# Raw-Bass single-layer kernel for the hybrid differential / MoBA attention block, with fp16 hi/lo split matmuls and hand-written semaphores

A Trainium2 kernel in raw Bass, reviewed for correctness before it was run.

## The reference

~~~python
import math
import jax, jax.numpy as jnp
from jax import lax
import numpy as np
D_MODEL = 1024
BATCH = 1
SEQ = 512
DEPTH = 1
DIFF_HEADS = 4
DIFF_QK_DIM = 64
DIFF_V_DIM = 2 * DIFF_QK_DIM
DIFF_WIDTH = DIFF_HEADS * DIFF_V_DIM
MOBA_HEADS = 8
MOBA_HEAD_DIM = 64
MOBA_WIDTH = MOBA_HEADS * MOBA_HEAD_DIM
MOBA_BLOCK = 256
MOBA_TOPK = 3
MOBA_Q_CHUNK = 16
MIX_WIDTH = DIFF_WIDTH + MOBA_WIDTH
IN_WIDTH = 4 * DIFF_WIDTH + 4 * MOBA_WIDTH
N_BUCKETS = 32
MAX_DISTANCE = 128
N_BIAS_HEADS = DIFF_HEADS + MOBA_HEADS
Q_BLOCK = 128
NORM_EPS = 1e-6
SUBLN_EPS = 1e-5
NEG = -1e30
kernel_name = "hymba_diff_moba_hybrid"
def rmsnorm(x, g, eps=NORM_EPS):
    xf = x.astype(jnp.float32)
    ms = jnp.mean(xf * xf, axis=-1, keepdims=True)
    return (xf * lax.rsqrt(ms + eps) * g.astype(jnp.float32)).astype(x.dtype)
def rel_bucket(dist):
    n = jnp.maximum(dist, 0)
    max_exact = N_BUCKETS // 2
    nf = jnp.maximum(n, 1).astype(jnp.float32)
    large = max_exact + (jnp.log(nf / max_exact) / math.log(MAX_DISTANCE / max_exact)
                         * (N_BUCKETS - max_exact)).astype(jnp.int32)
    large = jnp.minimum(large, N_BUCKETS - 1)
    return jnp.where(n < max_exact, n, large)
def diff_attention(q, k, v, lam, lambda_init, subln_g, bias_tab):
    B, H, S = q.shape[0], q.shape[1], q.shape[2]
    scale = DIFF_QK_DIM ** -0.5
    nqb = S // Q_BLOCK
    q_blocks = jnp.moveaxis(q.reshape(B, H, nqb, Q_BLOCK, 2, DIFF_QK_DIM), 2, 0)
    k_pos = jnp.arange(S)
    def one_block(args):
        qb, blk = args
        q_pos = blk * Q_BLOCK + jnp.arange(Q_BLOCK)
        dist = q_pos[:, None] - k_pos[None, :]
        bias = jnp.moveaxis(bias_tab[rel_bucket(dist)], -1, 0)
        logits = jnp.einsum('bhqcd,bhkcd->bhcqk', qb, k).astype(jnp.float32) * scale
        logits = logits + bias[None, :, None].astype(jnp.float32)
        logits = jnp.where(dist >= 0, logits, -jnp.inf)
        p = jax.nn.softmax(logits, axis=-1)
        w = p[:, :, 0] - lam * p[:, :, 1]
        return jnp.einsum('bhqk,bhkd->bhqd', w.astype(v.dtype), v)
    out = lax.map(one_block, (q_blocks, jnp.arange(nqb)))
    out = jnp.moveaxis(out, 0, 2).reshape(B, H, S, DIFF_V_DIM)
    return rmsnorm(out, subln_g, SUBLN_EPS) * (1.0 - lambda_init)
def moba_attention(q, k, v, bias_tab):
    B, H, S, D = q.shape
    scale = D ** -0.5
    nb = -(-S // MOBA_BLOCK)
    pad = nb * MOBA_BLOCK - S
    kp = jnp.pad(k, ((0, 0), (0, 0), (0, pad), (0, 0)))
    vp = jnp.pad(v, ((0, 0), (0, 0), (0, pad), (0, 0)))
    kb = kp.reshape(B, H, nb, MOBA_BLOCK, D)
    vb = vp.reshape(B, H, nb, MOBA_BLOCK, D)
    k_mean = jnp.mean(kb.astype(jnp.float32), axis=3)
    top = max(1, min(MOBA_TOPK, nb - 1))
    bias_flat = bias_tab.T.reshape(-1)
    head_off = (jnp.arange(H) * N_BUCKETS)[None, :, None, None, None]
    nc = S // MOBA_Q_CHUNK
    q_chunks = jnp.moveaxis(q.reshape(B, H, nc, MOBA_Q_CHUNK, D), 2, 0)
    gather_blocks = jax.vmap(jax.vmap(lambda blocks, idx: blocks[idx]))
    blk_off = jnp.arange(MOBA_BLOCK)
    def one_chunk(args):
        qb, ci = args
        t0 = ci * MOBA_Q_CHUNK
        q_pos = t0 + jnp.arange(MOBA_Q_CHUNK)
        cur = t0 // MOBA_BLOCK
        gate = jnp.einsum('bhqd,bhnd->bhqn', qb.astype(jnp.float32), k_mean)
        gate = jnp.where(jnp.arange(nb) < cur, gate, NEG)
        _, idx = lax.top_k(gate, top)
        valid = idx < cur
        k_sel = gather_blocks(kb, idx)
        v_sel = gather_blocks(vb, idx)
        k_sel_pos = idx[..., None] * MOBA_BLOCK + blk_off
        s_sel = jnp.einsum('bhqd,bhqtkd->bhqtk', qb, k_sel).astype(jnp.float32) * scale
        dist_sel = q_pos[:, None, None] - k_sel_pos
        s_sel = s_sel + bias_flat[head_off + rel_bucket(dist_sel)].astype(jnp.float32)
        s_sel = jnp.where(valid[..., None], s_sel, -jnp.inf)
        s_sel = s_sel.reshape(B, H, MOBA_Q_CHUNK, top * MOBA_BLOCK)
        k_own = lax.dynamic_slice_in_dim(kb, cur, 1, axis=2)[:, :, 0]
        v_own = lax.dynamic_slice_in_dim(vb, cur, 1, axis=2)[:, :, 0]
        dist_own = q_pos[:, None] - (cur * MOBA_BLOCK + blk_off)[None, :]
        bias_own = jnp.moveaxis(bias_tab[rel_bucket(dist_own)], -1, 0)
        s_own = jnp.einsum('bhqd,bhkd->bhqk', qb, k_own).astype(jnp.float32) * scale
        s_own = s_own + bias_own[None].astype(jnp.float32)
        s_own = jnp.where(dist_own >= 0, s_own, -jnp.inf)
        p = jax.nn.softmax(jnp.concatenate([s_sel, s_own], axis=-1), axis=-1)
        p_sel = p[..., :top * MOBA_BLOCK].reshape(B, H, MOBA_Q_CHUNK, top, MOBA_BLOCK)
        p_own = p[..., top * MOBA_BLOCK:]
        return (jnp.einsum('bhqtk,bhqtkd->bhqd', p_sel.astype(v.dtype), v_sel)
                + jnp.einsum('bhqk,bhkd->bhqd', p_own.astype(v.dtype), v_own))
    out = lax.map(one_chunk, (q_chunks, jnp.arange(nc)))
    return jnp.moveaxis(out, 0, 2).reshape(B, H, S, D)
def setup_inputs(seed: int = 0) -> dict:
    key = jax.random.key(seed)
    ks = jax.random.split(key, 8)
    x = jax.random.normal(ks[0], (BATCH, SEQ, D_MODEL), jnp.float32)
    norm_pre_g = 1.0 + 0.02 * jax.random.normal(ks[1], (DEPTH, D_MODEL), jnp.float32)
    w_in = jax.random.normal(ks[2], (DEPTH, D_MODEL, IN_WIDTH), jnp.float32) * D_MODEL ** -0.5
    diff_lambda = 0.1 * jax.random.normal(ks[3], (DEPTH, 4, DIFF_QK_DIM), jnp.float32)
    diff_subln_g = 1.0 + 0.02 * jax.random.normal(ks[4], (DEPTH, DIFF_V_DIM), jnp.float32)
    w_out = jax.random.normal(ks[5], (DEPTH, MIX_WIDTH, D_MODEL), jnp.float32) * MIX_WIDTH ** -0.5
    norm_post_g = 1.0 + 0.02 * jax.random.normal(ks[6], (DEPTH, D_MODEL), jnp.float32)
    rel_bias = 0.2 * jax.random.normal(ks[7], (N_BUCKETS, N_BIAS_HEADS), jnp.float32)
    return {"x": x, "norm_pre_g": norm_pre_g, "w_in": w_in, "diff_lambda": diff_lambda,
            "diff_subln_g": diff_subln_g, "w_out": w_out, "norm_post_g": norm_post_g,
            "rel_bias": rel_bias}
def reference(x, norm_pre_g, w_in, diff_lambda, diff_subln_g, w_out, norm_post_g, rel_bias):
    B, S, _ = x.shape
    splits = [DIFF_WIDTH, 2 * DIFF_WIDTH, 3 * DIFF_WIDTH, 4 * DIFF_WIDTH,
              4 * DIFF_WIDTH + MOBA_WIDTH, 4 * DIFF_WIDTH + 2 * MOBA_WIDTH,
              4 * DIFF_WIDTH + 3 * MOBA_WIDTH]
    bias_diff = rel_bias[:, :DIFF_HEADS]
    bias_moba = rel_bias[:, DIFF_HEADS:]
    for layer in range(DEPTH):
        h = rmsnorm(x, norm_pre_g[layer])
        u = jnp.einsum('bsd,de->bse', h, w_in[layer])
        dq, dk, dv, dg, mq, mk, mv, mg = jnp.split(u, splits, axis=-1)
        lambda_init = 0.8 - 0.6 * math.exp(-0.3 * layer)
        lp = diff_lambda[layer].astype(jnp.float32)
        lam = jnp.exp(jnp.sum(lp[0] * lp[1])) - jnp.exp(jnp.sum(lp[2] * lp[3])) + lambda_init
        to_qk = lambda t: jnp.transpose(t.reshape(B, S, DIFF_HEADS, 2, DIFF_QK_DIM), (0, 2, 1, 3, 4))
        dvh = jnp.transpose(dv.reshape(B, S, DIFF_HEADS, DIFF_V_DIM), (0, 2, 1, 3))
        a_out = diff_attention(to_qk(dq), to_qk(dk), dvh, lam, lambda_init,
                               diff_subln_g[layer], bias_diff)
        a_out = jnp.transpose(a_out, (0, 2, 1, 3)).reshape(B, S, DIFF_WIDTH) * jax.nn.silu(dg)
        to_h = lambda t: jnp.transpose(t.reshape(B, S, MOBA_HEADS, MOBA_HEAD_DIM), (0, 2, 1, 3))
        b_out = moba_attention(to_h(mq), to_h(mk), to_h(mv), bias_moba)
        b_out = jnp.transpose(b_out, (0, 2, 1, 3)).reshape(B, S, MOBA_WIDTH) * jax.nn.silu(mg)
        y = jnp.einsum('bse,ed->bsd', jnp.concatenate([a_out, b_out], axis=-1), w_out[layer])
        x = x + rmsnorm(y, norm_post_g[layer])
    return x
_drawn_inputs = setup_inputs
def setup_inputs(seed=0):
    import zlib
    import numpy as np
    out = dict(_drawn_inputs(seed))
    spreads = {}
    factors = {'diff_lambda': 8.0, 'diff_subln_g': 4.119, 'norm_post_g': 3.88}
    for name, (base, spread) in spreads.items():
        noise = np.random.default_rng([zlib.crc32(name.encode()), seed]).standard_normal(out[name].shape)
        drawn = base * np.exp(spread * noise) if base else spread * noise
        out[name] = __import__('jax').numpy.asarray(drawn.astype(out[name].dtype))
    for name, factor in factors.items():
        out[name] = (out[name] * factor).astype(out[name].dtype)
    return out
~~~

## The kernel

A first version; none has passed the check yet.

The kernel computes the whole layer on one core: pre-norm, input projection, differential attention, MoBA attention (plain causal attention at this length), gating, output projection, post-norm and residual. Matmul operands are split into fp16 high and low parts, and three products per pair recover near-fp32 accuracy. Attention steps run in a software pipeline of slots, and projection quarters fill the TensorE gaps. Every cross-engine dependency, and every same-engine one outside TensorE, is carried by a named counting semaphore, and large buffers are shared between phases to fit SBUF.

~~~python
import math
from contextlib import ExitStack
import concourse.bass as bass
from concourse import mybir
def bass_hymba_diff_moba_layer(
    nc: bass.Bass,
    x: bass.AP,
    norm_pre_g: bass.AP,
    w_in: bass.AP,
    diff_lambda: bass.AP,
    diff_subln_g: bass.AP,
    w_out: bass.AP,
    norm_post_g: bass.AP,
    rel_bias: bass.AP,
    out: bass.AP,
):
    fp32 = mybir.dt.float32
    fp16 = mybir.dt.float16
    ALU = mybir.AluOpType
    ACT = mybir.ActivationFunctionType
    P = 128
    SEQ, DM = x.shape[1], x.shape[2]
    TILES = SEQ // P
    KT = DM // P
    WIDTH = SEQ
    DH = 64
    CHUNKS = WIDTH // P
    DIFF_HEADS = 4
    HEADS = rel_bias.shape[1]
    BUCKETS = rel_bias.shape[0]
    MAX_DISTANCE = 128
    NORM_EPS, SUBLN_EPS = 1e-6, 1e-5
    LAMBDA_INIT = 0.8 - 0.6 * math.exp(-0.3 * 0)
    MASKED = -3e38
    W_SCALE = 64.0
    Q_SCALE = DH ** -0.5 / W_SCALE
    U_SCALE = 1.0 / W_SCALE
    GATE_SCALE = 2.0 * W_SCALE
    D = WIDTH
    GROUPS = [("v", 0, 2 * D), ("q", 0, 0), ("k", 0, D), ("g", 0, 3 * D),
              ("v", 1, 6 * D), ("k", 1, 5 * D), ("q", 1, 4 * D), ("g", 1, 7 * D)]
    IN_UNITS = len(GROUPS) * TILES
    Y_UNITS = 2 * TILES
    UNITS = IN_UNITS + Y_UNITS
    QUARTERS = 4 * (len(GROUPS) + 2)
    DOWN = list(range(TILES - 1, -1, -1))
    def unit_of(u):
        if u >= IN_UNITS:
            y = u - IN_UNITS
            return "y", y % 2, DOWN[y // 2], len(GROUPS) + y % 2
        kind, region, _ = GROUPS[u // TILES]
        i = u % TILES
        return kind, region, DOWN[i] if kind == "g" else i, u // TILES
    UNIT = {unit_of(u)[:3]: u for u in range(UNITS)}
    STEPS = [(r, t, c) for r in range(2) for t in DOWN for c in range(CHUNKS)]
    NSTEP = len(STEPS)
    SLOTS = NSTEP + 2
    HALF = NSTEP // 2
    FILL = []
    for j in range(SLOTS):
        if j < HALF:
            u = 3 * TILES + j
            FILL.append(([(u, 0), (u, 1)], [(u, 2), (u, 3)]))
        elif j < NSTEP:
            u, q = 3 * TILES + HALF + (j - HALF) // 2, 2 * (j % 2)
            FILL.append(([(u, q)], [(u, q + 1)]))
        else:
            u = 3 * TILES + HALF + HALF // 2 + j - NSTEP
            FILL.append(([(u, 0), (u, 1)], [(u, 2), (u, 3)]))
    FILL_END = [[u for part in FILL[j] for u, q in part if q == 3] for j in range(SLOTS)]
    LAST_UNITS = list(range(UNITS - 2, UNITS))
    SPLIT_AHEAD = 4
    SPLIT_IN_SLOT = [[3 * TILES + SPLIT_AHEAD + j] if 3 * TILES + SPLIT_AHEAD + j < QUARTERS else []
                     for j in range(SLOTS)]
    AT_SLOT = {DOWN[i]: HALF + 4 * (i + 1) + 3 for i in range(TILES - 1)}
    AT_SLOT[0] = SLOTS - 1
    POST_SLOT = {STEPS[i][:2]: i + 2 for i in range(NSTEP) if i % 4 == 3}
    PT_ORDER = [("x", 0), ("x", 2)]
    for j in range(SLOTS):
        if 1 <= j <= NSTEP:
            PT_ORDER.append(("p", j - 1))
        PT_ORDER += [("a", t) for t in DOWN if AT_SLOT[t] == j]
    PT_USE = {k: n for n, k in enumerate(PT_ORDER)}
    X_USES = 2
    def pt_use(*key):
        return PT_USE[key] - X_USES
    x_v = x[0].rearrange("(t p) d -> t p d", p=P)
    out_v = out[0].rearrange("(t p) d -> t p d", p=P)
    w_in_v = w_in[0].rearrange("(k p) n -> p k n", p=P)
    w_out_v = w_out[0].rearrange("(k p) n -> p k n", p=P)
    ROW = SEQ + P
    bias_rows = nc.dram_tensor("bias_rows", (HEADS, ROW), fp32, kind="Internal")
    strip_view = bass.AP(tensor=bias_rows, offset=0, ap=[[1, P], [ROW, HEADS], [1, SEQ]])
    def first_distance(b):
        exact = BUCKETS // 2
        if b <= exact:
            return b
        return next(n for n in range(exact, SEQ + 1)
                    if n == SEQ or min(exact + int(math.log(n / exact) / math.log(MAX_DISTANCE / exact)
                                                   * (BUCKETS - exact)), BUCKETS - 1) >= b)
    ctx = ExitStack()
    with ctx:
        def sb(name, shape, dt=fp32):
            return ctx.enter_context(nc.sbuf_tensor(name, shape, dt))
        def sem(name):
            return ctx.enter_context(nc.semaphore(name))
        arena = sb("arena", [P, 4 * DM])
        x_sb = arena[:, :].rearrange("p (t d) -> p t d", t=TILES)
        neglog = arena[:, 0:2 * DM].rearrange("p (b m n) -> p b m n", b=2, m=2)
        probs = arena[:, 2 * DM:4 * DM].rearrange("p (b m n) -> p b m n", b=2, m=2)
        area = sb("area", [P, 4 * DM])
        ht = area[:, :].bitcast(fp16).rearrange("p (h k s) -> p h k s", h=2, k=KT)
        at = area[:, 0:2 * DM].bitcast(fp16).rearrange("p (b h e s) -> p b h e s", b=2, h=2, e=KT)
        y_sb = area[:, 2 * DM:4 * DM].rearrange("p (b d) -> p b d", b=2)
        stage = sb("stage", [P, 4, 2 * WIDTH])
        w_hi = sb("w_hi", [P, 3, KT, WIDTH], fp16)
        w_lo = sb("w_lo", [P, 3, KT, WIDTH], fp16)
        q_hi = sb("q_hi", [P, 2 * CHUNKS, SEQ], fp16)
        q_lo = sb("q_lo", [P, 2 * CHUNKS, SEQ], fp16)
        k_hi = sb("k_hi", [P, 2 * CHUNKS, SEQ], fp16)
        k_lo = sb("k_lo", [P, 2 * CHUNKS, SEQ], fp16)
        v_hi = sb("v_hi", [P, TILES, 2 * WIDTH], fp16)
        v_lo = sb("v_lo", [P, TILES, 2 * WIDTH], fp16)
        gates = sb("gates", [P, 2, TILES, WIDTH])
        strips = sb("strips", [P, HEADS, SEQ])
        pt_hi = sb("pt_hi", [P, 2, 2, SEQ], fp16)
        pt_lo = sb("pt_lo", [P, 2, 2, SEQ], fp16)
        g_row = sb("g_row", [P, DM])
        subln = sb("subln", [P, 2 * DH])
        tanh_sb = sb("tanh_sb", [P, 2, WIDTH])
        heads_out = sb("heads_out", [P, WIDTH])
        junk = sb("junk", [P, DM], fp16)
        ident = sb("ident", [P, P])
        negmax = sb("negmax", [P, NSTEP, 2])
        sums = sb("sums", [P, NSTEP, 2])
        rsums = sb("rsums", [P, NSTEP, 2])
        ratio = sb("ratio", [P, HALF])
        lam_in = sb("lam_in", [P, 4, DH])
        lam_junk = sb("lam_junk", [P, 2, DH])
        lam_dot = sb("lam_dot", [P, 2])
        lam_exp = sb("lam_exp", [P, 2])
        neglam = sb("neglam", [P, 1])
        minus_half = sb("minus_half", [P, 4])
        x_sq = sb("x_sq", [P, TILES])
        x_ms = sb("x_ms", [P, TILES])
        x_rstd = sb("x_rstd", [P, TILES])
        sub_sq = sb("sub_sq", [P, TILES, DIFF_HEADS])
        sub_ms = sb("sub_ms", [P, TILES, DIFF_HEADS])
        sub_rstd = sb("sub_rstd", [P, TILES, DIFF_HEADS])
        y_sq = sb("y_sq", [P, TILES, 2])
        y_sum = sb("y_sum", [P, TILES])
        y_ms = sb("y_ms", [P, TILES])
        y_rstd = sb("y_rstd", [P, TILES])
        row_sb = tanh_sb[0:HEADS, :, :].rearrange("p b n -> p (b n)")[:, 0:ROW]
        rel_t = tanh_sb[0:HEADS, :, :].rearrange("p b n -> p (b n)")[:, ROW:ROW + BUCKETS]
        unit_ps = ctx.enter_context(nc.psum_tensor("unit_ps", [P, 2, 512], fp32))
        score_ps = ctx.enter_context(nc.psum_tensor("score_ps", [P, 2, 512], fp32))
        pt_ps = ctx.enter_context(nc.psum_tensor("pt_ps", [P, 2, 512], fp32))
        o_ps = ctx.enter_context(nc.psum_tensor("o_ps", [P, 2, 512], fp32))
        xt_banks = [pt_ps, score_ps]
        x_loaded = [sem(f"x_loaded{t}") for t in range(TILES)]
        gpre_loaded = sem("gpre_loaded")
        gpost_loaded = sem("gpost_loaded")
        small_loaded = sem("small_loaded")
        rel_loaded = sem("rel_loaded")
        rows_stored = sem("rows_stored")
        strips_loaded = sem("strips_loaded")
        w_loaded = [sem(f"w_loaded{i}") for i in range(4)]
        xres_loaded = sem("xres_loaded")
        stored = [sem(f"stored{i}") for i in range(2)]
        split_hi = sem("split_hi")
        split_lo = sem("split_lo")
        consts_ready = sem("consts_ready")
        ident_zero = sem("ident_zero")
        x_squared = sem("x_squared")
        x_mean = sem("x_mean")
        x_rstd_ready = sem("x_rstd_ready")
        xs_ready = sem("xs_ready")
        ht_hi_ready = sem("ht_hi_ready")
        ht_ready = sem("ht_ready")
        unit_done = sem("unit_done")
        unit_read = sem("unit_read")
        unit_freed = sem("unit_freed")
        row_built = sem("row_built")
        row_masked = sem("row_masked")
        lam_dots = sem("lam_dots")
        lam_exps = sem("lam_exps")
        lam_ready = sem("lam_ready")
        score_ready = sem("score_ready")
        logits_ready = sem("logits_ready")
        exp_done = sem("exp_done")
        rsum_ready = sem("rsum_ready")
        ratio_ready = sem("ratio_ready")
        combined = sem("combined")
        pt_ready = sem("pt_ready")
        pt_read = sem("pt_read")
        pt_freed = sem("pt_freed")
        values_done = sem("values_done")
        o_freed = sem("o_freed")
        sub_squared = sem("sub_squared")
        sub_mean = sem("sub_mean")
        sub_rstd_ready = sem("sub_rstd_ready")
        sub_scaled = sem("sub_scaled")
        gate_subln = sem("gate_subln")
        diff_gated = sem("diff_gated")
        gated = sem("gated")
        y_copied = sem("y_copied")
        y_squared = sem("y_squared")
        y_summed = sem("y_summed")
        y_mean = sem("y_mean")
        y_rstd_ready = sem("y_rstd_ready")
        y_scaled = sem("y_scaled")
        y_ready = sem("y_ready")
        block = ctx.enter_context(nc.Block())
        @block.sync
        def _(sp):
            def load_quarter(n):
                if n >= 4:
                    sp.wait_ge(split_lo, n - 3)
                g, k = n // 4, 2 * (n % 4)
                if g < len(GROUPS):
                    col = GROUPS[g][2]
                    src = w_in_v[:, k:k + 2, col:col + WIDTH]
                else:
                    col = (g - len(GROUPS)) * WIDTH
                    src = w_out_v[:, k:k + 2, col:col + WIDTH]
                sp.dma_start(stage[:, n % 4, :].rearrange("p (k n) -> p k n", k=2), src)\
                    .then_inc(w_loaded[n % 4], 16)
            sp.dma_start(x_sb[:, 0, :], x_v[0]).then_inc(x_loaded[0], 16)
            load_quarter(0)
            load_quarter(1)
            for t in range(1, TILES):
                sp.dma_start(x_sb[:, t, :], x_v[t]).then_inc(x_loaded[t], 16)
                if t < 3:
                    load_quarter(t + 1)
            for n in range(4, 8):
                load_quarter(n)
            sp.wait_ge(row_built, 1)
            sp.dma_start(bias_rows.ap(), row_sb).then_inc(rows_stored, 16)
            load_quarter(8)
            sp.wait_ge(rows_stored, 16)
            sp.dma_start(strips[:, :, :], strip_view).then_inc(strips_loaded, 16)
            sp.wait_ge(xs_ready, TILES)
            sp.dma_start(g_row[:, :], norm_post_g[0].partition_broadcast(P)).then_inc(gpost_loaded, 16)
            for n in range(9, QUARTERS):
                load_quarter(n)
            sp.wait_ge(split_lo, QUARTERS)
            sp.dma_start(stage[:, :, :], x[0].rearrange("(t p) d -> p t d", p=P)).then_inc(xres_loaded, 16)
            for i, t in enumerate(DOWN):
                sp.wait_ge(y_ready, i + 1)
                sp.dma_start(out_v[t], y_sb[:, t % 2, :]).then_inc(stored[t % 2], 16)
            for i in range(2):
                sp.wait_ge(stored[i], 16 * (TILES // 2))
        @block.gpsimd
        def _(pool):
            nc.gpsimd.memset(ident[:, :], 0.0).then_inc(ident_zero, 1)
            nc.gpsimd.memset(minus_half[:, :], -0.5).then_inc(consts_ready, 1)
            pool.wait_ge(ident_zero, 1)
            nc.gpsimd.affine_select(out=ident[:, :], in_=ident[:, :], compare_op=ALU.not_equal, fill=1.0,
                                    base=0, pattern=[[-1, P]], channel_multiplier=1).then_inc(consts_ready, 1)
            pool.wait_ge(consts_ready, 2)
            for t in range(TILES):
                pool.wait_ge(x_squared, t + 1)
                nc.gpsimd.tensor_scalar(x_ms[:, t:t + 1], x_sq[:, t:t + 1], 1.0 / DM, NORM_EPS,
                                        ALU.mult, ALU.add).then_inc(x_mean, 1)
                pool.wait_ge(x_mean, t + 1)
                nc.gpsimd.tensor_tensor(x_rstd[:, t:t + 1], x_ms[:, t:t + 1], minus_half[:, 0:1],
                                        ALU.pow).then_inc(x_rstd_ready, 1)
            nc.gpsimd.memset(row_sb[:, 0:P - 1], MASKED).then_inc(row_masked, 1)
            pool.wait_ge(rel_loaded, 16)
            for b in range(BUCKETS):
                lo = first_distance(b)
                hi = first_distance(b + 1) if b + 1 < BUCKETS else SEQ + 1
                last = nc.gpsimd.tensor_copy(row_sb[:, P - 1 + lo:P - 1 + hi],
                                             rel_t[:, b:b + 1].to_broadcast([HEADS, hi - lo]))
                if b == BUCKETS - 1:
                    last.then_inc(row_built, 1)
            pool.wait_ge(small_loaded, 32)
            for t in DOWN:
                pool.wait_ge(unit_freed, UNIT["g", 0, t] + 1)
                g = gates[:, 0, t, :].rearrange("p (h d) -> p h d", h=DIFF_HEADS)
                nc.gpsimd.tensor_tensor(g, g, subln[:, :].unsqueeze(1).to_broadcast([P, DIFF_HEADS, 2 * DH]),
                                        ALU.mult).then_inc(gate_subln, 1)
            keep = (1.0 - LAMBDA_INIT) ** 2
            for i, t in enumerate(DOWN):
                pool.wait_ge(sub_squared, DIFF_HEADS * (i + 1))
                nc.gpsimd.tensor_scalar(sub_ms[:, t, :], sub_sq[:, t, :], 1.0 / (2 * DH * keep),
                                        SUBLN_EPS / keep, ALU.mult, ALU.add).then_inc(sub_mean, 1)
                pool.wait_ge(sub_mean, i + 1)
                nc.gpsimd.tensor_tensor(sub_rstd[:, t, :], sub_ms[:, t, :], minus_half[:, :],
                                        ALU.pow).then_inc(sub_rstd_ready, 1)
            for i, t in enumerate(DOWN):
                pool.wait_ge(y_squared, 2 * (i + 1))
                nc.gpsimd.tensor_tensor(y_sum[:, t:t + 1], y_sq[:, t, 0:1], y_sq[:, t, 1:2],
                                        ALU.add).then_inc(y_summed, 1)
                pool.wait_ge(y_summed, i + 1)
                nc.gpsimd.tensor_scalar(y_ms[:, t:t + 1], y_sum[:, t:t + 1], 1.0 / DM,
                                        NORM_EPS * W_SCALE ** 2, ALU.mult, ALU.add).then_inc(y_mean, 1)
                pool.wait_ge(y_mean, i + 1)
                nc.gpsimd.tensor_tensor(y_rstd[:, t:t + 1], y_ms[:, t:t + 1], minus_half[:, 0:1],
                                        ALU.pow).then_inc(y_rstd_ready, 1)
        @block.tensor
        def _(pe):
            def x_transposes(t):
                pe.wait_ge(xs_ready, t + 1)
                if t >= 2:
                    pe.wait_ge(ht_ready, t - 1)
                for k in range(KT):
                    last = nc.tensor.transpose(xt_banks[t % 2][:, k // 4, (k % 4) * P:(k % 4 + 1) * P],
                                               x_sb[:, t, k * P:(k + 1) * P], ident[:, :])
                last.then_inc(pt_ready if t % 2 == 0 else score_ready, 1)
            def unit_quarter(u, q):
                kind, half, i, g = unit_of(u)
                bank = unit_ps[:, u % 2, :]
                if q == 0:
                    if u >= IN_UNITS + 2:
                        pe.wait_ge(y_copied, u - 1 - IN_UNITS)
                    elif u >= 2:
                        pe.wait_ge(unit_freed, u - 1)
                    if kind == "y":
                        pe.wait_ge(pt_freed, pt_use("a", i) + 1)
                    else:
                        pe.wait_ge(ht_ready, i + 1 if kind in "vg" else TILES)
                pe.wait_ge(split_lo, 4 * g + q + 1)
                for k in (2 * q, 2 * q + 1):
                    wh, wl = w_hi[:, g % 3, k, :], w_lo[:, g % 3, k, :]
                    if kind in "qk":
                        cols = slice(i * P, (i + 1) * P)
                        terms = [(wh[:, cols], ht[:, 0, k, :]), (wh[:, cols], ht[:, 1, k, :]),
                                 (wl[:, cols], ht[:, 0, k, :])]
                    elif kind == "y":
                        ah, al = at[:, i % 2, 0, k, :], at[:, i % 2, 1, k, :]
                        terms = [(ah, wh), (ah, wl), (al, wh)]
                    else:
                        rows = slice(i * P, (i + 1) * P)
                        hh, hl = ht[:, 0, k, rows], ht[:, 1, k, rows]
                        terms = [(hh, wh), (hh, wl), (hl, wh)]
                    for n, (a, b) in enumerate(terms):
                        last = nc.tensor.matmul(bank, a, b, start=(k == 0 and n == 0),
                                                stop=(k == KT - 1 and n == 2))
                if q == 3:
                    last.then_inc(unit_done, 1)
            def scores(i):
                r, t, c = STEPS[i]
                ch, n = r * CHUNKS + c, (t + 1) * P
                pe.wait_ge(unit_freed, max(UNIT["q", r, c], UNIT["k", r, c]) + 1)
                if i >= 1:
                    pe.wait_ge(logits_ready, 2 * i)
                rows = slice(t * P, (t + 1) * P)
                for n_term, (qs, ks) in enumerate(((q_hi, k_hi), (q_hi, k_lo), (q_lo, k_hi))):
                    for m in range(2):
                        part = slice(m * DH, (m + 1) * DH)
                        last = nc.tensor.matmul(score_ps[:, m, 0:n], qs[part, ch, rows], ks[part, ch, 0:n],
                                                start=(n_term == 0), stop=(n_term == 2))
                last.then_inc(score_ready, 1)
            def p_transposes(i):
                r, t, c = STEPS[i]
                if r == 0:
                    pe.wait_ge(combined, i + 1)
                else:
                    pe.wait_ge(exp_done, 2 * (i + 1))
                if pt_use("p", i):
                    pe.wait_ge(pt_freed, pt_use("p", i))
                for m in range(1 + r):
                    for k in range(t + 1):
                        cols = slice(k * P, (k + 1) * P)
                        last = nc.tensor.transpose(pt_ps[:, m, cols], probs[:, i % 2, m, cols], ident[:, :])
                last.then_inc(pt_ready, 1)
            def values(i):
                r, t, c = STEPS[i]
                o = i // 4
                if i % 4 == 0 and o >= 2:
                    pe.wait_ge(o_freed, o - 1)
                pe.wait_ge(unit_freed, UNIT["v", r, t] + 1)
                pe.wait_ge(pt_freed, pt_use("p", i) + 1)
                width = 2 * DH // (1 + r)
                for m in range(1 + r):
                    col = c * P + m * width
                    src = slice(r * WIDTH + col, r * WIDTH + col + width)
                    for k in range(t + 1):
                        ks = slice(k * P, (k + 1) * P)
                        ph, pl = pt_hi[:, i % 2, m, ks], pt_lo[:, i % 2, m, ks]
                        for n, (a, b) in enumerate(((ph, v_hi), (ph, v_lo), (pl, v_hi))):
                            last = nc.tensor.matmul(o_ps[:, o % 2, col:col + width], a, b[:, k, src],
                                                    start=(k == 0 and n == 0), stop=(k == t and n == 2))
                last.then_inc(values_done, 1)
            def a_transposes(t):
                pe.wait_ge(gated, TILES - t)
                pe.wait_ge(pt_freed, pt_use("a", t))
                for e in range(KT):
                    last = nc.tensor.transpose(pt_ps[:, e // 4, (e % 4) * P:(e % 4 + 1) * P],
                                               gates[:, e // 4, t, (e % 4) * P:(e % 4 + 1) * P], ident[:, :])
                last.then_inc(pt_ready, 1)
            pe.wait_ge(consts_ready, 2)
            x_transposes(0)
            x_transposes(1)
            for u in range(3 * TILES):
                for q in range(4):
                    unit_quarter(u, q)
                if u + 2 < TILES:
                    x_transposes(u + 2)
            for j in range(SLOTS):
                if j < NSTEP:
                    scores(j)
                for u, q in FILL[j][0]:
                    unit_quarter(u, q)
                if j >= 2:
                    values(j - 2)
                if 1 <= j <= NSTEP:
                    p_transposes(j - 1)
                for u, q in FILL[j][1]:
                    unit_quarter(u, q)
                for t in DOWN:
                    if AT_SLOT[t] == j:
                        a_transposes(t)
            for u in LAST_UNITS:
                for q in range(4):
                    unit_quarter(u, q)
        @block.scalar
        def _(act):
            last_square = []
            def square(dst, src, done, count):
                if last_square:
                    act.wait_ge(*last_square.pop())
                n = src.shape[-1]
                nc.scalar.activation(junk[:, 0:n], src, ACT.Square, accum_out=dst).then_inc(done, 1)
                last_square.append((done, count))
            def split(n):
                g, k = n // 4, 2 * (n % 4)
                act.wait_ge(w_loaded[n % 4], 16 * (n // 4 + 1))
                if g >= 3:
                    act.wait_ge(unit_done, 4 * (g - 2))
                nc.scalar.activation(w_hi[:, g % 3, k:k + 2, :],
                                     stage[:, n % 4, :].rearrange("p (k n) -> p k n", k=2),
                                     ACT.Copy, scale=W_SCALE).then_inc(split_hi, 1)
            def unit(u):
                kind, r, i, g = unit_of(u)
                if kind == "y":
                    act.wait_ge(y_copied, u - IN_UNITS + 1)
                    square(y_sq[:, i, r:r + 1], y_sb[:, i % 2, r * WIDTH:(r + 1) * WIDTH], y_squared,
                           u - IN_UNITS + 1)
                    return
                act.wait_ge(unit_done, u + 1)
                src = unit_ps[:, u % 2, :]
                if kind == "g":
                    act.wait_ge(unit_freed, u - 1)
                    ins = nc.scalar.activation(tanh_sb[:, u % 2, :], src, ACT.Tanh, scale=0.5 * U_SCALE)
                elif kind == "v":
                    ins = nc.scalar.activation(v_hi[:, i, r * WIDTH:(r + 1) * WIDTH], src, ACT.Copy,
                                               scale=U_SCALE)
                elif kind == "q":
                    ins = nc.scalar.activation(q_hi[:, r * CHUNKS + i, :], src, ACT.Copy, scale=Q_SCALE)
                else:
                    ins = nc.scalar.activation(k_hi[:, r * CHUNKS + i, :], src, ACT.Copy, scale=U_SCALE)
                ins.then_inc(unit_read, 1)
            def x_hi(t):
                if t % 2 == 0:
                    act.wait_ge(pt_ready, t // 2 + 1)
                else:
                    act.wait_ge(score_ready, t // 2 + 1)
                nc.scalar.activation(ht[:, 0, :, t * P:(t + 1) * P],
                                     xt_banks[t % 2][:, :, :].rearrange("p b (k s) -> p (b k) s", s=P),
                                     ACT.Copy).then_inc(ht_hi_ready, 1)
            def exps(i):
                r, t, c = STEPS[i]
                n = (t + 1) * P
                if i >= 2:
                    act.wait_ge(pt_ready, PT_USE["p", i - 2] + 1)
                for m in range(2):
                    act.wait_ge(logits_ready, 2 * i + m + 1)
                    nc.scalar.activation(probs[:, i % 2, m, 0:n], neglog[:, i % 2, m, 0:n], ACT.Exp,
                                         bias=negmax[:, i, m:m + 1], scale=-1.0,
                                         accum_out=sums[:, i, m:m + 1]).then_inc(exp_done, 1)
            def p_hi(i):
                r, t, c = STEPS[i]
                n = (t + 1) * P
                if i >= 2:
                    act.wait_ge(values_done, i - 1)
                act.wait_ge(pt_ready, PT_USE["p", i] + 1)
                nc.scalar.activation(pt_hi[:, i % 2, 0:1 + r, 0:n], pt_ps[:, 0:1 + r, 0:n],
                                     ACT.Copy).then_inc(pt_read, 1)
            def a_hi(t):
                act.wait_ge(pt_ready, PT_USE["a", t] + 1)
                if t < 2:
                    act.wait_ge(unit_done, UNIT["y", 1, t + 2] + 1)
                nc.scalar.activation(at[:, t % 2, 0, :, :].rearrange("p (b k) s -> p b k s", b=2),
                                     pt_ps[:, :, :].rearrange("p b (k s) -> p b k s", s=P),
                                     ACT.Copy, scale=1.0 / GATE_SCALE).then_inc(pt_read, 1)
            act.dma_start(g_row[:, :], norm_pre_g[0].partition_broadcast(P)).then_inc(gpre_loaded, 16)
            with nc.allow_non_contiguous_dma(reason="32 x 12 table, transposed once"):
                act.dma_start(rel_t, rel_bias.rearrange("b h -> h b")).then_inc(rel_loaded, 16)
            act.dma_start(lam_in[:, :, :], diff_lambda[0].partition_broadcast(P)).then_inc(small_loaded, 16)
            act.dma_start(subln[:, :], diff_subln_g[0].partition_broadcast(P)).then_inc(small_loaded, 16)
            for t in range(TILES):
                act.wait_ge(x_loaded[t], 16)
                square(x_sq[:, t:t + 1], x_sb[:, t, :], x_squared, t + 1)
                if t == 0:
                    split(0)
                    split(1)
                if t >= 1:
                    x_hi(t - 1)
                if t in (1, 2):
                    split(t + 1)
            x_hi(TILES - 1)
            act.wait_ge(lam_dots, 2)
            nc.scalar.activation(lam_exp[:, :], lam_dot[:, :], ACT.Exp).then_inc(lam_exps, 1)
            for u in range(3 * TILES):
                split(u + SPLIT_AHEAD)
                unit(u)
            for j in range(SLOTS):
                if j < NSTEP:
                    exps(j)
                if j >= 1 and j <= NSTEP:
                    p_hi(j - 1)
                for n in SPLIT_IN_SLOT[j]:
                    split(n)
                for u in FILL_END[j]:
                    unit(u)
                for (r, t), s in POST_SLOT.items():
                    if s == j and r == 0:
                        act.wait_ge(o_freed, TILES - t)
                        for h in range(DIFF_HEADS):
                            square(sub_sq[:, t, h:h + 1], heads_out[:, h * P:(h + 1) * P], sub_squared,
                                   DIFF_HEADS * (TILES - 1 - t) + h + 1)
                for t in DOWN:
                    if AT_SLOT[t] == j:
                        a_hi(t)
            for u in LAST_UNITS:
                unit(u)
        @block.vector
        def _(dve):
            def split(n):
                g, k = n // 4, 2 * (n % 4)
                dve.wait_ge(split_hi, n + 1)
                nc.vector.scalar_tensor_tensor(w_lo[:, g % 3, k:k + 2, :],
                                               stage[:, n % 4, :].rearrange("p (k n) -> p k n", k=2), W_SCALE,
                                               w_hi[:, g % 3, k:k + 2, :], ALU.mult,
                                               ALU.subtract).then_inc(split_lo, 1)
            def unit(u):
                kind, r, i, g = unit_of(u)
                src = unit_ps[:, u % 2, :]
                if kind == "y":
                    dve.wait_ge(unit_done, u + 1)
                    if i < 2:
                        dve.wait_ge(stored[i % 2], 16)
                    nc.vector.tensor_copy(y_sb[:, i % 2, r * WIDTH:(r + 1) * WIDTH], src)\
                        .then_inc(y_copied, 1)
                    return
                dve.wait_ge(unit_read, u + 1)
                if kind == "g":
                    ins = nc.vector.scalar_tensor_tensor(gates[:, r, i, :], tanh_sb[:, u % 2, :], 1.0, src,
                                                         ALU.add, ALU.mult)
                else:
                    if kind == "v":
                        hi, lo = (a[:, i, r * WIDTH:(r + 1) * WIDTH] for a in (v_hi, v_lo))
                    elif kind == "q":
                        hi, lo = (a[:, r * CHUNKS + i, :] for a in (q_hi, q_lo))
                    else:
                        hi, lo = (a[:, r * CHUNKS + i, :] for a in (k_hi, k_lo))
                    ins = nc.vector.scalar_tensor_tensor(lo, src, Q_SCALE if kind == "q" else U_SCALE, hi,
                                                         ALU.mult, ALU.subtract)
                ins.then_inc(unit_freed, 1)
            def x_norm(t):
                dve.wait_ge(x_rstd_ready, t + 1)
                if t == 0:
                    dve.wait_ge(gpre_loaded, 16)
                nc.vector.scalar_tensor_tensor(x_sb[:, t, :], x_sb[:, t, :], x_rstd[:, t:t + 1], g_row[:, :],
                                               ALU.mult, ALU.mult).then_inc(xs_ready, 1)
            def x_lo(t):
                dve.wait_ge(ht_hi_ready, t + 1)
                last = nc.vector.tensor_tensor(
                    ht[:, 1, :, t * P:(t + 1) * P],
                    xt_banks[t % 2][:, :, :].rearrange("p b (k s) -> p (b k) s", s=P),
                    ht[:, 0, :, t * P:(t + 1) * P], ALU.subtract)
                last.then_inc(ht_ready, 1)
            def logits(i):
                r, t, c = STEPS[i]
                n = (t + 1) * P
                if i >= 2:
                    dve.wait_ge(exp_done, 2 * (i - 1))
                dve.wait_ge(score_ready, X_USES + i + 1)
                for m in range(2):
                    h = c if r == 0 else DIFF_HEADS + 2 * c + m
                    nc.vector.tensor_tensor_reduce(out=neglog[:, i % 2, m, 0:n], in0=score_ps[:, m, 0:n],
                                                   in1=strips[:, h, 0:n][:, ::-1], scale=-1.0, scalar=-MASKED,
                                                   op0=ALU.add, op1=ALU.min,
                                                   accum_out=negmax[:, i, m:m + 1]).then_inc(logits_ready, 1)
            def normalizers(i):
                r, t, c = STEPS[i]
                n = (t + 1) * P
                dve.wait_ge(exp_done, 2 * (i + 1))
                nc.vector.reciprocal(rsums[:, i, :], sums[:, i, :]).then_inc(rsum_ready, 1)
                if r == 0:
                    dve.wait_ge(rsum_ready, i + 1)
                    if i == 0:
                        dve.wait_ge(lam_ready, 1)
                    nc.vector.scalar_tensor_tensor(ratio[:, i:i + 1], rsums[:, i, 1:2], neglam[:, :],
                                                   sums[:, i, 0:1], ALU.mult, ALU.mult).then_inc(ratio_ready, 1)
                    dve.wait_ge(ratio_ready, i + 1)
                    p0, p1 = probs[:, i % 2, 0, 0:n], probs[:, i % 2, 1, 0:n]
                    nc.vector.scalar_tensor_tensor(p0, p1, ratio[:, i:i + 1], p0, ALU.mult,
                                                   ALU.add).then_inc(combined, 1)
            def p_lo(i):
                r, t, c = STEPS[i]
                n = (t + 1) * P
                dve.wait_ge(pt_read, pt_use("p", i) + 1)
                nc.vector.tensor_tensor(pt_lo[:, i % 2, 0:1 + r, 0:n], pt_ps[:, 0:1 + r, 0:n],
                                        pt_hi[:, i % 2, 0:1 + r, 0:n], ALU.subtract).then_inc(pt_freed, 1)
            def a_lo(t):
                dve.wait_ge(pt_read, pt_use("a", t) + 1)
                nc.vector.scalar_tensor_tensor(
                    at[:, t % 2, 1, :, :].rearrange("p k s -> p (k s)"),
                    pt_ps[:, :, :].rearrange("p b n -> p (b n)"), 1.0 / GATE_SCALE,
                    at[:, t % 2, 0, :, :].rearrange("p k s -> p (k s)"), ALU.mult,
                    ALU.subtract).then_inc(pt_freed, 1)
            def head_rows(r, t):
                i0 = r * HALF + 4 * (TILES - 1 - t)
                o = i0 // 4
                dve.wait_ge(values_done, i0 + 4)
                dve.wait_ge(rsum_ready, i0 + 4)
                if o:
                    dve.wait_ge(diff_gated if o <= TILES else gated, o if o <= TILES else o - TILES)
                heads = DIFF_HEADS * (1 + r)
                f = rsums[:, i0:i0 + 4, 0] if r == 0 else rsums[:, i0:i0 + 4, :].rearrange("p i m -> p (i m)")
                nc.vector.tensor_tensor(heads_out[:, :].rearrange("p (h d) -> p h d", h=heads),
                                        o_ps[:, o % 2, :].rearrange("p (h d) -> p h d", h=heads),
                                        f.unsqueeze(2).to_broadcast([P, heads, WIDTH // heads]),
                                        ALU.mult).then_inc(o_freed, 1)
                return o
            def gate_diff(t):
                i = TILES - 1 - t
                dve.wait_ge(sub_rstd_ready, i + 1)
                ho = heads_out[:, :].rearrange("p (h d) -> p h d", h=DIFF_HEADS)
                nc.vector.tensor_tensor(ho, ho,
                                        sub_rstd[:, t, :].unsqueeze(2).to_broadcast([P, DIFF_HEADS, P]),
                                        ALU.mult).then_inc(sub_scaled, 1)
                dve.wait_ge(sub_scaled, i + 1)
                dve.wait_ge(gate_subln, i + 1)
                nc.vector.tensor_tensor(gates[:, 0, t, :], heads_out[:, :], gates[:, 0, t, :],
                                        ALU.mult).then_inc(diff_gated, 1)
            def gate_moba(t):
                o = head_rows(1, t)
                dve.wait_ge(o_freed, o + 1)
                nc.vector.tensor_tensor(gates[:, 1, t, :], heads_out[:, :], gates[:, 1, t, :],
                                        ALU.mult).then_inc(gated, 1)
            def finish_rows(t):
                i = TILES - 1 - t
                dve.wait_ge(y_rstd_ready, i + 1)
                if i == 0:
                    dve.wait_ge(gpost_loaded, 16)
                    dve.wait_ge(xres_loaded, 16)
                row = y_sb[:, t % 2, :]
                nc.vector.scalar_tensor_tensor(row, row, y_rstd[:, t:t + 1], g_row[:, :], ALU.mult,
                                               ALU.mult).then_inc(y_scaled, 1)
                dve.wait_ge(y_scaled, i + 1)
                nc.vector.tensor_tensor(row, row, stage[:, t, :], ALU.add).then_inc(y_ready, 1)
            x_norm(0)
            split(0)
            split(1)
            x_norm(1)
            x_lo(0)
            split(2)
            x_norm(2)
            x_lo(1)
            split(3)
            x_norm(3)
            x_lo(2)
            x_lo(3)
            dve.wait_ge(small_loaded, 32)
            for i in range(2):
                nc.vector.tensor_tensor_reduce(out=lam_junk[:, i, :], in0=lam_in[:, 2 * i, :],
                                               in1=lam_in[:, 2 * i + 1, :], scale=1.0, scalar=0.0,
                                               op0=ALU.mult, op1=ALU.add,
                                               accum_out=lam_dot[:, i:i + 1]).then_inc(lam_dots, 1)
            for u in range(3 * TILES):
                split(u + SPLIT_AHEAD)
                unit(u)
                if u == 2:
                    dve.wait_ge(lam_exps, 1)
                    nc.vector.scalar_tensor_tensor(neglam[:, :], lam_exp[:, 1:2], -LAMBDA_INIT,
                                                   lam_exp[:, 0:1], ALU.add, ALU.subtract)\
                        .then_inc(lam_ready, 1)
            dve.wait_ge(strips_loaded, 16)
            for j in range(SLOTS):
                if j < NSTEP:
                    logits(j)
                if j >= 1 and j <= NSTEP:
                    p_lo(j - 1)
                if j < NSTEP:
                    normalizers(j)
                for (r, t), s in POST_SLOT.items():
                    if s == j and r == 1:
                        gate_moba(t)
                for n in SPLIT_IN_SLOT[j]:
                    split(n)
                for u in FILL_END[j]:
                    unit(u)
                for (r, t), s in POST_SLOT.items():
                    if s == j and r == 0:
                        head_rows(0, t)
                    if s + 1 == j and r == 0:
                        gate_diff(t)
                for t in DOWN:
                    if AT_SLOT[t] == j:
                        a_lo(t)
                for t in DOWN[:-1]:
                    if UNIT["y", 1, t] in (FILL_END[j - 1] if j else []):
                        finish_rows(t)
            for u in LAST_UNITS:
                unit(u)
                if u == LAST_UNITS[0]:
                    finish_rows(1)
            finish_rows(0)
_INS = ["x", "norm_pre_g", "w_in", "diff_lambda", "diff_subln_g", "w_out", "norm_post_g", "rel_bias"]
def kernel(**inputs):
    import numpy as _np
    import concourse.bacc as _bacc
    from concourse import mybir as _mybir
    from concourse.bass_utils import run_bass_kernel_spmd as _run
    nc = _bacc.Bacc("TRN2", target_bir_lowering=False, num_devices=1)
    arrays, args = {}, []
    for name in _INS:
        a = _np.ascontiguousarray(inputs[name])
        arrays[f"in_{name}_dram"] = a
        args.append(nc.dram_tensor(f"in_{name}_dram", a.shape, _mybir.dt.from_np(a.dtype),
                                   kind="ExternalInput").ap())
    shape = arrays["in_x_dram"].shape
    args.append(nc.dram_tensor("out_dram", shape, _mybir.dt.float32, kind="ExternalOutput").ap())
    bass_hymba_diff_moba_layer(nc, *args)
    r = _run(nc, [arrays], core_ids=[0])
    return r.results[0]["out_dram"]
~~~

## The check

The check is the build for the chip, then a run in the instruction-level simulator with its race detector on. The run must end, and the outputs must be finite and agree with the reference within bounds. The ways it can end:

A. it passes
B. a data race: two accesses to the same memory (SBUF, PSUM or DRAM) that nothing orders, a PSUM bank conflict among them
C. a semaphore race: a wait that different increments can meet, or an increment or clear that is not ordered with a wait and can change what the wait sees
D. deadlock or hang: instructions wait on each other for ever, whether the build finds the cycle, the simulator stops, or the run times out
E. NaN or inf turns up in an output or on the way
F. wrong values: finite, but they differ from the reference by more than the check allows
G. a read of memory that was never written or still holds another tile's data, or an access out of bounds
H. the build refuses the kernel: no space, an operand or instruction that the hardware rules do not allow, or a check of the builder such as low-precision accumulation
I. the chip stops the program with an error

## The review, before the run

**SBUF space.** The large tensors through `lam_junk` come to 212,288 bytes per partition. The small ones add about 350 bytes, or 544 if each is rounded to 32 bytes. The Trainium skill's SBUF page gives about 208 KiB usable, which is 212,992 bytes. It fits with little to spare. The four PSUM tensors take two banks each, exactly eight.

**Weights.** `load_quarter(n)` waits `split_lo >= n-3`, so stage slot `n % 4` has been consumed. ACT waits `unit_done >= 4*(g-2)` before reusing slot `g % 3`, which is the last unit of group g-3. Quarter 39 is split in slot 23, and the first y unit runs in slot 24. Safe.

**PSUM.**
- `unit_ps`: unit u waits `unit_freed >= u-1`, or `y_copied >= u-33` from u=34. Either means u-2 was released.
- `score_ps`: `logits_ready >= 2*i`.
- `pt_ps`: `pt_freed >= pt_use(...)`. DVE reads only after `pt_read` (for the x uses, `ht_hi_ready`), so ACT and DVE never share the bank.
- `o_ps`: `o_freed >= o-1`.
- Accumulation groups sharing an `o_ps` bank run one after another, so a later `start` cannot spoil an open group.

**Counts.** The order is x0, x2, p0..p22, a3, p23..p26, a2, p27..p30, a1, p31, a0. PE, ACT and DVE all follow it. `a_transposes(0)` waits for 35, which is 32 p uses plus three a uses. `score_ready` is offset by the two x uses.

**Deadlock.** The start-up chain and slots 0, 16, 23, 24 and 31 to 33 were walked. Each wait refers to an earlier slot, or to an earlier place in the same slot on another engine. `stored[i % 2] >= 16` for t=1 and t=0 follows `finish_rows(3)` and `finish_rows(2)`, in slots 28 and 32. No cycle found.

**Shared buffers.**
- `tanh_sb` over `row_sb`: unit 12's tanh follows `exps(0)`, which follows logits, `strips_loaded` and `rows_stored`.
- `at` and `y_sb` over `ht`: the first writes follow the last g unit in PE order.
- `neglog` and `probs` over `x_sb`: all x transposes are complete by then.
- `gate_moba` reads gates that DVE wrote. Ordering passes through PE's `unit_freed` wait and `values_done`.

**Indices.** The reversed strip gives `p + n - 1 - k - 127 = q - k`. Bucket ranges cover 0..512 without empty spans. With two blocks, MoBA's selected block plus its own block is ordinary causal attention. `-3e38` stays finite through the negation and goes to 0 in Exp.

**Numerics: least trusted place.** `square` writes its elementwise result to `junk`, declared `sb("junk", [P, DM], fp16)`, whose largest finite value is 65504. For x this is harmless, with squares around 25.

For y units the source is `y_sb`, a plain copy of PSUM. It still carries `W_SCALE = 64`; the code knows this, since the epsilon is `NORM_EPS * W_SCALE ** 2`. Any |y| above 4 therefore squares to more than 65536.

Size of y: the sub-norm leaves unit RMS, times 4.119, times 0.8, giving about 3.3. The SiLU of a unit normal has RMS near 0.6, so the differential half is about 1.97 RMS over 512 of 1024 columns. With `w_out` at 1/32 standard deviation, y has standard deviation about 1.4. Four is only 2.9 sigma, or about 0.4% of entries. That is a few hundred in unit 32 alone.

Those entries become inf in `junk`. The fp32 `accum_out` may still be right, but a non-finite value has been written on the way. If the accumulator sums the rounded output, `y_sq` is inf as well.

The `sub_sq` squares carry a smaller version of the same risk. `diff_lambda` is multiplied by 8, so lambda can pass 64, and row 0 of `heads_out` is (1 - lambda)·v. A very large lambda would also strain fp16 `pt_hi`.

**Other doubts.** The negative-step operand, `pow` on GpSimd and the tight SBUF could each be refused by the build. If the simulator ignores inf in a scratch output, the kernel may pass.

Chances: A 13%, B 7%, C 2%, D 3%, E 57%, F 6%, G 2%, H 9%, I 1%.

Forecast: E.

## The result

The version passed the check.

## Why

No earlier try or reduced run is shown. The pass covers the whole kernel in the simulator, on the inputs that were checked; the reasons below come from the code.

**The squares.** `square` writes to `junk`, an fp16 tensor, and takes the sum through `accum_out=dst`. No line reads `junk`. The Trainium skill's page "ScalarE activation tables: per-element evaluation and per-set limits" says the accumulator adds the fp32 results, so rounding in `junk` need not reach `y_sq`. The correct output fits that. `y_sb` carries `W_SCALE`, matched by `NORM_EPS * W_SCALE ** 2`. Summing `junk` in a second instruction would have exposed any overflow. The pass does not show whether an inf was stored in `junk` and went unreported, or never arose.

**SBUF.** The listed tensors come to 212,644 bytes per partition against about 208 KiB. By that count an fp32 `junk`, 2,048 bytes more, would not fit.

**Transpose bank order.** `pt_ps` serves x, p and a uses, and all three engines count the p and a uses through `PT_USE`. `pt_ready` includes the two x uses; `pt_read` and `pt_freed` do not, so `pt_use` subtracts `X_USES`. Dropping the subtraction in `a_transposes(0)` would ask `pt_freed` for 37. Only 36 increments exist, and the last comes from the use that waits, so PE would hang.

**Probabilities.** `act.wait_ge(pt_ready, PT_USE["p", i - 2] + 1)` keeps exps off a `probs` half until its transposes are done. For differential heads PE waits on `combined`, so DVE's in-place update comes first. Waiting there on `exp_done` would race with that update.

**Gates without a direct wait.** `gate_moba(3)` reads what unit 28 wrote. PE waits `unit_freed >= 29` at the first quarter of unit 30, in slot 20. It issues `values(19)` in slot 21, and DVE waits `values_done >= 20`. Tiles 2, 1 and 0 are covered by units 31, 32 and 33 in slots 22, 24 and 26, ahead of `gate_moba` in slots 25, 29 and 33.

**Output rows.** Units 36 and 37 refill the `y_sb` half of tile 3. Their wait on `stored[1] >= 16` is met by the store after `finish_rows(3)` in slot 28. Tile 0 likewise follows `finish_rows(2)` in slot 32. `finish_rows(1)` would need a slot 34, which does not exist; the tail runs it after unit 38. Without that call, `finish_rows(0)` would raise `y_scaled` only to 3 and then wait for 4, so DVE would hang and SP would wait for a third `y_ready`.

**DRAM round trip.** `sp.wait_ge(rows_stored, 16)` separates the store of `bias_rows` from the overlapping read. Without it the strips could load before the rows land.

**Numerics.** Three fp16 products per operand pair keep most of fp32 accuracy. A logit masked with `-3e38` stays finite and becomes 0 in Exp. With two blocks of 256, top-k picks one block, so MoBA is plain causal attention.

The outputs stayed within bounds for the inputs that were checked. No value of lambda or y is shown, so the margin in `pt_hi` and `junk` is unknown.

## On a chip

`row_built` is raised only by the last of 32 GpSimd copies. All twelve partitions belong to one Q7 core by the Trainium skill's GPSIMD page, but that page does not say that the last copy's completion covers the earlier writes. Nothing shown says what ScalarE stores for an fp16 overflow, and no hardware run or timing is shown.

## The review in hindsight

The walk over banks, counts and aliased buffers was right and supported the low odds on B, C, D and G. The forecast turned on this step: "The fp32 `accum_out` may still be right, but a non-finite value has been written on the way." It gave most of its weight to an inf in a scratch tensor ending the check, although its last doubt left that open.

Two things spoke against that before any run. The check asks that the outputs be finite, though letter E also names an inf on the way, and no line reads `junk`. The activation-table page says the accumulator adds fp32 results, so the sentence about summing rounded output did not need to stay open. The estimate of y beyond 4 was sound as arithmetic, but it concerned bytes that nothing consumes.

The build doubts (negative-step operand, `pow` on GpSimd, tight SBUF) were listed without a rule against them, and the build took all three. `row_built` on the last copy alone was not examined.

## What to carry to other kernels

When only the rounding of an elementwise result to fp16 may overflow, follow it to a reader before calling it a fault: an elementwise result that nobody reads differs from the fp32 sum taken beside it. Check on which side of the rounding the accumulator sits. Where several kinds of use share one bank, derive every engine's count from one ordered list, and recount each semaphore that skips some of the uses.
